# A change to a kernel

A Trainium2 kernel in raw Bass for eight cores. Each change is traced through the code before it is run; then its result is given, and at the end why.

## The inputs

From the reference program:

~~~python
D_MODEL = 1024
BATCH = 8
SEQ = 2048
DEPTH = 2
GRID_W = 64
CTX_LEN = 256
N_MIXERS = 2
N_HEADS = 16
HEAD_DIM = D_MODEL // N_HEADS
NA_KH = 8
NA_KW = 16
NA_QCB = NA_KW
NA_KCB = 2 * NA_KW
WA_KV_HEADS = 4
WA_GROUPS = N_HEADS // WA_KV_HEADS
WA_WINDOW = 128
WA_BLOCK = 128
D_FF = 2816
FFN_RES = 0.5
ROPE_BASE = 10000.0
N_MOD = 9
ALPHA = (2 * DEPTH) ** 0.25
BETA = (8 * DEPTH) ** -0.25
LN_EPS = 1e-5
NEG_INF = -1e30
N_NA_LAYERS = (DEPTH + 1) // 2
N_WA_LAYERS = DEPTH // 2
def setup_inputs(seed: int = 0) -> dict:
    key = jax.random.key(seed)
    ks = jax.random.split(key, 16)
    f32 = jnp.float32
    dq = N_HEADS * HEAD_DIM
    dkv = WA_KV_HEADS * HEAD_DIM
    def nrm(k, shape, s):
        return jax.random.normal(k, shape, f32) * s
    return {
        "x": nrm(ks[0], (BATCH, SEQ, D_MODEL), 1.0),
        "c": nrm(ks[1], (BATCH, D_MODEL), 1.0),
        "ctx": nrm(ks[2], (BATCH, CTX_LEN, D_MODEL), 1.0),
        "c_ctx": nrm(ks[3], (D_MODEL,), 1.0),
        "w_mod": nrm(ks[4], (DEPTH, D_MODEL, N_MOD * D_MODEL), 0.5 * D_MODEL ** -0.5),
        "b_mod": nrm(ks[5], (DEPTH, N_MOD * D_MODEL), 0.02),
        "ln_g": 1.0 + nrm(ks[6], (DEPTH, 3, D_MODEL), 0.02),
        "ln_b": nrm(ks[7], (DEPTH, 3, D_MODEL), 0.02),
        "ffn_w_in": nrm(ks[8], (DEPTH, 2, D_MODEL, 2 * D_FF), D_MODEL ** -0.5),
        "ffn_w_out": nrm(ks[9], (DEPTH, 2, D_FF, D_MODEL), BETA * D_FF ** -0.5),
        "na_w_qkv": nrm(ks[10], (N_NA_LAYERS, D_MODEL, 3 * dq), D_MODEL ** -0.5),
        "na_w_o": nrm(ks[11], (N_NA_LAYERS, dq, D_MODEL), BETA * dq ** -0.5),
        "na_rpb": nrm(ks[12], (N_NA_LAYERS, N_HEADS, 2 * NA_KH - 1, 2 * NA_KW - 1), 0.1),
        "wa_w_qkv": nrm(ks[13], (N_WA_LAYERS, D_MODEL, dq + 2 * dkv), D_MODEL ** -0.5),
        "wa_w_o": nrm(ks[14], (N_WA_LAYERS, dq, D_MODEL), BETA * dq ** -0.5),
        "wa_sinks": nrm(ks[15], (N_WA_LAYERS, N_HEADS), 0.5),
    }
~~~

## The kernel

This version passes the check below. Parts that the changes do not touch are left out, as marked.

~~~python
import itertools
import numpy as np
from contextlib import ExitStack
import concourse.bass as bass
import concourse.mybir as mybir
from concourse.bass_utils import run_bass_kernel_spmd
F32 = mybir.dt.float32
BF16 = mybir.dt.bfloat16
AF = mybir.ActivationFunctionType
ALU = mybir.AluOpType
D = 1024
KC = 8
S = 2048
CT = 256
T = S + CT
FF = 2816
NH = 16
GW = 64
ROWS = 32
DEPTH = 2
ALPHA = (2 * DEPTH) ** 0.25
LN_EPS = 1e-5
NEG = -1e30
SLOT = 2048
NSLOT = 9
LOOKAHEAD = 3
FC = 22
PART = 11
MODW = 256
NMOD = 9 * D // MODW
LPS = NMOD // 3
TILES = [(0, 512), (512, 512), (1024, 512), (1536, 512), (2048, 256)]
def rs_na(r):
    return min(max(r - 4, 0), ROWS - 8)
def tiles_of(l):
    if l == 0:
        return [(64 * r, 64 * rs_na(r), 512) for r in range(ROWS)] + [(S + 64 * i, 0, 0) for i in range(4)]
    out = []
    for i in range(16):
        lo, hi = max(i - 1, 0), min(i + 1, 15)
        out += [(128 * i, 128 * lo, 128 * (hi - lo + 1))] * 2
    return out
def key_blocks(k0, n):
    blocks = [[(n, 128, 16, 0)], [(n + 128, 128, 17, 0)]]
    ends = []
    k = k0
    while k < k0 + n:
        p = k % 128
        w_ = min(128 - p, k0 + n - k)
        (blocks.append if w_ == 128 else ends.extend)([(k - k0, w_, k // 128, p)])
        k += w_
    return blocks + [ends] if ends else blocks
def schedule():
    steps = []
# ... lines 55 to 60 left out
    def get(key):
        loads.append(key)
        steps.append(("get", len(loads) - 1))
        return len(loads) - 1
    def mod_step(count=1):
        for _ in range(count):
            if modq:
                l, i = modq.pop(0)
                steps.append(("mod", l, i, get(("mod", l, i))))
    def mod_ensure(l, ii, n=LPS):
        while modq and modq[0] < (l, LPS * ii + n):
            mod_step()
    def drip():
        if carry:
            steps.extend(carry.pop(0)[1])
    def before(t):
        while any(g[0] == t for g in carry):
            drip()
    def ln_groups(l, i, t, k, nxt):
        gs = [[("lnA", t, k)], [("lnB", t, k)]]
        for c in range(0, KC, 2):
            g = [("apply", l, i, t, k, c)]
            if nxt is not None and t in nxt[2]:
                g.append(("u", nxt[0], nxt[1], t, c))
            gs.append(g)
        if nxt is None:
            gs[-1].append(("store", t))
        return gs
# ... lines 89 to 113 left out
    def ffn(l, w, tiles, nxt):
        i = 0 if w == 0 else 2
        mod_ensure(l, i, 2 * LPS // 3 if (l, w) == (0, 0) else LPS)
        for part in range(2):
            j0 = PART * part
            def av(j, t, wi):
                before(t)
                steps.append(("av", j - j0, t, wi, t == tiles[-1]))
                drip()
# ... lines 123 to 149 left out
            wis = [get(("wout", l, w, j, min(2, j0 + PART - j))) for j in range(j0, j0 + PART, 2)]
            def out(t, c, last):
                bank = n_out[0] % 4 if part else 4 + n_out[0] % 4
                n_out[0] += 1
                steps.append(("out", l, i, c, t, PART, bank, wis, last))
# ... lines 155 to 160 left out
            mod_step()
    def na_fill(pr, bank, tabs):
        wi = get(("qkw", pr))
        for t in range(5):
# ... lines 165 to 170 left out
        wi = tabs[pr] = get(("vtb", pr))
        for t in range(5):
            b = bank()
            for half in range(2):
                steps.append(("pj", 0, "v", pr, t, half, b, wi, False))
                yield
    def wa_kfill(g, bank):
        wi = get(("kw", g))
        for t in range(8):
            b = bank()
            for half in range(2):
                steps.append(("pj", 1, "k", 2 * g, t, half, b, wi, False))
                yield
        steps.append(("pj", 1, "kc", 2 * g, 8, 1, bank(), wi, True))
        yield
    def wa_qfill(pr, bank):
        wi = get(("qw", pr))
        for t in range(8):
            b = bank()
            for half in range(2):
                steps.append(("pj", 1, "q", pr, t, half, b, wi, t == 7 and half == 1))
                yield
    def mod_fill(count):
        for _ in range(count):
            mod_step()
            yield
    def mixer(l, qtiles, nxt):
# ... lines 198 to 200 left out
        def first_bank():
            turn[0] += 1
            return turn[0] % 4
        def aux_bank():
            return 7
        if l == 0:
# ... lines 207 to 223 left out
        X, G = n_tile[0], n_group[0]
        def spread(g):
            pr, ii, q0, k0, n = tl[4 * g]
            steps.append(("bd", l, G + g, pr, q0, X + 4 * g))
        def scores(x):
            if x % 4 == 0 and x + 4 < len(tl):
                spread(x // 4 + 1)
            pr, ii, q0, k0, n = tl[x]
            steps.append(("S", l, X + x, pr, ii, q0, k0, n, tabs.get(pr), l == 0 and ii == per - 1))
        def turned(x):
            og = (x - 6) // 4 if x >= 6 and (x - 6) % 4 == 0 and (x - 6) // 4 < len(tl) // 4 else None
            if og is not None:
                opr, oq = tl[4 * og][0], tl[4 * og][2]
                og = (G + og, opr, oq)
            tile = tl[x] if x < len(tl) else None
            if tile or og:
                steps.append(("T", l, X + x, tile, og))
        def product(x):
            pr, ii, q0, k0, n = tl[x]
            steps.append(("PV", l, X + x, pr, k0, n))
            if x % 4 == 3:
                steps.append(("norm", l, X + x - 3, G + x // 4))
        kgen = [None]
# ... lines 247 to 250 left out
        for x in range(len(tl) + 7):
# ... lines 252 to 254 left out
            if x < len(tl):
                pr, ii = tl[x][:2]
                if ii == 0:
                    gens, pieces = [], 0
                    if pr < 7:
                        if l == 0:
                            gens, pieces = [mod_fill(2), na_fill(pr + 1, aux_bank, tabs)], 32
                        else:
                            if pr % 2 == 0:
                                kgen[0] = wa_kfill(pr // 2 + 1, aux_bank) if pr < 6 else iter(())
                            gens = [mod_fill(1), itertools.islice(kgen[0], 10), wa_qfill(pr + 1, aux_bank)]
                            pieces = 26
                    else:
                        gens, pieces = [mod_fill(4)], 4
                    fill = itertools.chain(*gens)
# ... lines 270 to 279 left out
        wo = [get(("wo", l, j)) for j in range(4)]
        def out(t, c, last):
            bank = n_out[0] % 4
            n_out[0] += 1
            steps.append(("out", l, 1, c, t, 0, bank, wo, last))
# ... lines 285 to 297 left out
    def __init__(self, e):
        self.e = e
        self.got = {}
    def wait_ge(self, s, value):
        if value > self.got.get(id(s), 0):
            self.got[id(s)] = value
            self.e.wait_ge(s, value)
def build_program():
    nc = bass.Bass("TRN2", target_bir_lowering=False, dynamic_dma_scratch_size=4096)
    def din(name, shape):
        return nc.dram_tensor(name, list(shape), F32, kind="ExternalInput").ap()
# ... lines 309 to 317 left out
    na_qk = din("na_w_qk", [8, 128, KC * 256])
    na_vt = din("na_w_v_tb", [8, 128, KC * 128 + 960])
    na_o = din("na_w_o", [D, D])
    wa_q = din("wa_w_q", [8, 128, KC * 256])
    wa_k = din("wa_w_k", [4, 128, KC * 256])
    wa_v = din("wa_w_v", [128, KC * 256])
    wa_o = din("wa_w_o", [D, D])
    wa_sk = din("wa_sk", [128, NH])
    rope_cs = din("rope_cs", [128, 8, 2, 256])
    consts = din("consts", [128, 3, 128])
    outT = nc.dram_tensor("outT", [D, S], F32, kind="ExternalOutput").ap()
    steps, loads = schedule()
    with ExitStack() as es:
        def sb(name, shape, dt):
            return es.enter_context(nc.sbuf_tensor(name, list(shape), dt))
        hT = sb("hT", [128, KC, T], F32)
        uT = sb("uT", [128, KC, T], BF16)
        ring = sb("ring", [128, NSLOT, SLOT], BF16)
        ARENA_N = (PART + 1) * T
        arena = sb("arena", [128, ARENA_N], BF16)
        work = sb("work", [128, 9216], BF16)
# ... lines 339 to 352 left out
        psum = es.enter_context(nc.psum_tensor("psum", [128, 8 * 512], F32))
        banks = [psum[:, 512 * i:512 * (i + 1)] for i in range(8)]
        ident, onesd = cst[:, 0, :], cst[:, 1, :]
        mask = cst[:, 2, :]
        def shaped(flat, shape):
            if len(shape) == 1:
                return flat
            names = " ".join(f"a{i}" for i in range(len(shape)))
            return flat.rearrange(f"p ({names}) -> p {names}", **{f"a{i}": int(n) for i, n in enumerate(shape)})
        def view(buf, off, shape, dt=BF16):
            n = int(np.prod(shape))
            if dt == F32:
                return shaped(buf[:, off:off + 2 * n].bitcast(F32), shape)
            return shaped(buf[:, off:off + n], shape)
        def ring_view(si, off, shape):
            return shaped(ring[:, si, off:off + int(np.prod(shape))], shape)
        gT = view(arena, 0, [PART, T])
        qO = view(arena, 0, [8, T])
        kT = view(arena, 8 * T, [2, T])
# ... lines 372 to 379 left out
        PTb = view(work, 1536, [2, 768])
        Osb = view(work, 3072, [2, 4, 64])
        qbd = view(work, 3584, [2, 4, 128])
        rope = view(work, 5120, [8, 2, 256])
        rot = view(arena, 0, [8, T // 2], F32)[:, 0:4, S // 2:T // 2]
        def turn_bank(x):
            b = banks[4 + x % 2].bitcast(BF16)
            return b[:, 0:768], b[:, 768:1024]
        def sem(name):
            return es.enter_context(nc.semaphore("s_" + name))
        s_init, s_cst, s_rope, s_outd = sem("init"), sem("cst"), sem("rope_in"), sem("outd")
# ... lines 391 to 395 left out
        s_av, s_sa, s_g, s_y, s_z = sem("av"), sem("sa"), sem("g"), sem("y"), sem("z")
        s_zq, s_st, s_mean, s_m2, s_var, s_lnv, s_rstd = (sem(n) for n in ("zq", "st", "mean", "m2", "var", "lnv", "rstd"))
        s_sub, s_mul, s_aff = sem("sub"), sem("mul"), sem("aff")
        s_bd, s_pj, s_pe, s_rm, s_rp, s_sk, s_zq0 = sem("bd"), sem("pj"), sem("pj_act"), sem("rope_mul"), sem("rope"), sem("sink"), sem("bd_zero")
        s_S, s_m, s_ex, s_T, s_ptd, s_pta = (sem(n) for n in ("scores", "max", "exp", "turned", "pt_dve", "pt_act"))
        s_half, s_pv, s_rc, s_nm, s_ota, s_otd = (sem(n) for n in ("half", "pv", "recip", "normed", "ot_act", "ot_dve"))
        def flat(wi, width):
            return ring[:, wi % NSLOT, 0:width]
        def load_dma(wi):
# ... lines 405 to 418 left out
            if key[0] == "vtb":
                return flat(wi, KC * 128 + 960), na_vt[key[1]]
            if key[0] == "qw":
                return flat(wi, KC * 256), wa_q[key[1]]
            if key[0] == "kw":
                return flat(wi, KC * 256), wa_k[key[1]]
            return flat(wi, KC * 256), wa_v
        def landed(wi):
            return 16 * (wi // NSLOT + 1)
        def turned_by_act(l, x):
            return x % 3 == 1 if l == 0 else x % 4 != 3
        def ln_col(l, i):
            return l * 3 + i + 1
        def u_engine(l, i, c):
            return "dve" if (l, i) == (0, 0) and c < 4 else "act" if (l, i) == (0, 0) and c < 6 else "pool"
# ... lines 434 to 437 left out
        def _(e):
# ... lines 439 to 441 left out
            e.dma_start(out=lnb_sb[:], in_=lnb).then_inc(s_init, 16)
            e.dma_start(out=sk_sb[:], in_=wa_sk).then_inc(s_init, 16)
            for t, (off, n) in enumerate(TILES):
                if t == 1:
# ... lines 446 to 460 left out
        INIT = 16 * 5
        @block.gpsimd
        def _(e):
            w = Waiter(e)
            e.dma_start(out=cst[:], in_=consts).then_inc(s_cst, 16)
            def load(wi):
                if wi < len(loads):
                    dst, src = load_dma(wi)
                    e.dma_start(out=dst, in_=src).then_inc(s_slot[wi % NSLOT], 16)
            for wi in range(LOOKAHEAD):
                load(wi)
# ... lines 472 to 474 left out
            for st in steps:
                if st[0] == "get":
                    wi = st[1] + LOOKAHEAD
                    if wi >= NSLOT:
                        w.wait_ge(*used[wi - NSLOT])
                    load(wi)
                elif st[0] == "mod":
# ... lines 482 to 491 left out
                            used[wi] = (s_y, n_y)
                elif st[0] == "pj":
                    n_pj += st[5] == 1
                    if st[5] == 1 and st[1] == 1 and st[2] in ("k", "q"):
                        n_rp += 1
                    elif st[5] == 1:
                        n_pe += 1
                    ready[st[1], st[2], st[3]] = (n_pe, n_rp)
                    if st[8]:
                        used[st[7]] = (s_pj, n_pj)
                elif st[0] == "zero":
                    if n_s:
                        w.wait_ge(s_S, n_s)
                    e.memset(qbd, 0.0).then_inc(s_zq0, 1)
                    n_zero += 1
                elif st[0] == "bd":
                    _, l, g, pr, q0, x0 = st
                    w.wait_ge(s_zq0, n_zero)
                    if n_s:
                        w.wait_ge(s_S, n_s)
                    w.wait_ge(s_pe, ready[l, "q", pr][0])
                    w.wait_ge(s_rp, ready[l, "q", pr][1])
                    for h in range(2):
                        p0 = 64 * h
# ... lines 516 to 518 left out
                        else:
                            m = e.tensor_copy(out=qbd[p0:p0 + 64, g % 2, h::2, :], in_=qv.rearrange("p (a b) -> p a b", a=2))
                    m.then_inc(s_bd, 1)
                elif st[0] == "S":
                    n_s += 1
                    if st[9]:
                        used[st[8]] = (s_S, n_s)
                elif st[0] == "rope":
                    w.wait_ge(s_aff, n_aff)
                    e.dma_start(out=rope, in_=rope_cs).then_inc(s_rope, 16)
                elif st[0] == "apply":
                    n_aff += 2
                elif st[0] == "u" and u_engine(st[1], st[2], st[4]) == "pool":
# ... lines 532 to 546 left out
        def _(e):
            w = Waiter(e)
            w.wait_ge(s_init, INIT)
            e.activation(out=scb[:], in_=ccs[:], func=AF.Silu).then_inc(s_scb, 1)
            z_at = {}
            n_av = n_z = n_stc = n_mul = n_var = 0
# ... lines 553 to 555 left out
            def exps(upto):
                while pend and pend[0][0] <= upto:
                    x, l, n, count = pend.pop(0)
                    extra = l
                    w.wait_ge(s_m, count)
                    if x - 2 in t_at:
                        w.wait_ge(s_T, t_at[x - 2])
                    base = 1024 * (x % 2)
                    e.activation(out=Pb[:, x % 2, 0:n + 256 + extra], in_=psum[:, base + 512 - n:base + 768 + extra], func=AF.Exp,
                                 scale=1.0, bias=nm[:, x % 8:x % 8 + 1], accum_out=sums[:, x % 8:x % 8 + 1]).then_inc(s_ex, 1)
            for st in steps:
# ... lines 567 to 593 left out
                elif st[0] == "sq":
# ... lines 595 to 600 left out
                    e.activation(out=zb[:, b, 0:n], in_=hT[:, c, off:off + n], func=AF.Copy)
                    e.activation(out=zq[:, b, 0:n], in_=hT[:, c, off:off + n], func=AF.Square).then_inc(s_zq, 1)
                    n_stc += 1
                elif st[0] == "lnA":
# ... lines 605 to 607 left out
                    w.wait_ge(s_st, KC * n_var)
                    e.activation(out=mean_sb[:, k, 0:n], in_=banks[4 + 2 * k][:, 0:n], func=AF.Copy).then_inc(s_mean, 1)
                elif st[0] == "lnB":
                    _, t, k = st
                    n = TILES[t][1]
                    w.wait_ge(s_zero, 1)
                    w.wait_ge(s_var, n_var)
                    e.activation(out=tmpA[:, k, 0:n], in_=tmpA[:, k, 0:n], func=AF.Ln, bias=eps_col[:, 0:1]).then_inc(s_lnv, 1)
                    w.wait_ge(s_lnv, n_var)
                    e.activation(out=tmpA[:, k, 0:n], in_=tmpA[:, k, 0:n], func=AF.Exp, scale=-0.5).then_inc(s_rstd, 1)
                elif st[0] == "apply":
                    _, l, i, t, k, c0 = st
# ... lines 620 to 627 left out
                elif st[0] == "pj":
                    _, l, kind, pr, t, half, b, wi, last = st
                    if half == 0:
                        continue
                    n_pj += 1
                    if l == 0 and kind in ("k", "q"):
                        off, n = TILES[t]
                        w.wait_ge(s_pj, n_pj)
                        dst = qO[:, pr, off:off + n] if kind == "q" else kT[:, pr % 2, off:off + n]
                        e.activation(out=dst, in_=banks[b][:, 0:n], func=AF.Copy, scale=0.125 if kind == "q" else 1.0).then_inc(s_pe, 1)
                    elif l == 0:
                        n = 4 if t < 4 else 2
                        w.wait_ge(s_pj, n_pj)
                        e.activation(out=Vn[:, pr % 2, 4 * t:4 * t + n, :].rearrange("p a b -> p (a b)"), in_=banks[b][:, 0:128 * n],
                                     func=AF.Copy).then_inc(s_pe, 1)
                    elif kind == "v":
                        w.wait_ge(s_pj, n_pj)
                        e.activation(out=Vw[:, 2 * t:2 * t + 2, :].rearrange("p a b -> p (a b)"), in_=banks[b][:, :],
                                     func=AF.Copy).then_inc(s_pe, 1)
                    elif kind == "kc":
                        w.wait_ge(s_pj, n_pj)
                        e.activation(out=kT[:, pr // 2 % 2, S:T], in_=banks[b][:, 0:256], func=AF.Copy, scale=0.125).then_inc(s_pe, 1)
                elif st[0] == "S":
                    _, l, x, pr, ii, q0, k0, n, wi, last = st
                    n_s += 1
                    pend.append((x, l, n, n_s))
                elif st[0] == "T":
# ... lines 655 to 657 left out
                    if tile:
                        exps(x)
                        if turned_by_act(l, x):
                            nb = 128 * len(key_blocks(tile[3], tile[4]))
                            w.wait_ge(s_T, n_t)
                            if x - 2 in t_at:
                                w.wait_ge(s_pv, n_pv_at[x - 2])
                            e.activation(out=PTb[:, x % 2, 0:nb], in_=turn_bank(x)[0][:, 0:nb], func=AF.Copy).then_inc(s_pta, 1)
                    if og and turned_by_act(l, x):
                        w.wait_ge(s_T, n_t)
                        e.activation(out=qO[:, og[1], og[2]:og[2] + 256], in_=turn_bank(x)[1], func=AF.Copy).then_inc(s_ota, 1)
                    if tile:
                        exps(x + 2)
        @block.vector
        def _(e):
# ... lines 673 to 675 left out
            for l in range(DEPTH):
                for i in range(3):
                    a = 1.0 if (l == DEPTH - 1 and i == 2) else ALPHA
                    e.tensor_scalar(out=lng_sb[:, l, i, :], in0=lng_sb[:, l, i, :], scalar1=a, scalar2=None,
                                    op0=ALU.mult).then_inc(s_lnsc, 1)
                    e.tensor_scalar(out=lnb_sb[:, l, i, :], in0=lnb_sb[:, l, i, :], scalar1=a, scalar2=None,
                                    op0=ALU.mult).then_inc(s_lnsc, 1)
# ... lines 683 to 687 left out
            for st in steps:
                if st[0] == "mod":
                    _, l, i, wi = st
                    NJ = MODW // 128
# ... lines 692 to 730 left out
                elif st[0] == "out":
# ... lines 732 to 744 left out
                    e.scalar_tensor_tensor(out=hv, in0=banks[bank][:, 0:n], scalar=Gcol[:, l, i, c, s_:s_ + 1],
                                           in1=hv, op0=ALU.mult, op1=ALU.add).then_inc(s_z, 1)
                elif st[0] == "lnA":
                    _, t, k = st
                    n = TILES[t][1]
                    n_m2 += 1
                    w.wait_ge(s_mean, n_m2)
                    e.tensor_tensor(out=tmpA[:, k, 0:n], in0=mean_sb[:, k, 0:n], in1=mean_sb[:, k, 0:n], op=ALU.mult).then_inc(s_m2, 1)
                    w.wait_ge(s_m2, n_m2)
                    w.wait_ge(s_st, KC * n_m2)
                    e.tensor_tensor(out=tmpA[:, k, 0:n], in0=banks[5 + 2 * k][:, 0:n], in1=tmpA[:, k, 0:n],
                                    op=ALU.subtract).then_inc(s_var, 1)
                elif st[0] == "apply":
# ... lines 758 to 763 left out
                    for c in (c0, c0 + 1):
                        hv = hT[:, c, off:off + n]
                        n_mul += 1
                        w.wait_ge(s_sub, n_mul)
                        e.tensor_tensor(out=hv, in0=hv, in1=tmpA[:, k, 0:n], op=ALU.mult).then_inc(s_mul, 1)
                    aff_at[t] = n_mul
                elif st[0] == "pj":
                    _, l, kind, pr, t, half, b, wi, last = st
                    if half == 0:
                        continue
                    n_pj += 1
                    if l == 1 and kind in ("k", "q"):
                        n_rp += 1
                        dst = qO[:, pr, 256 * t:256 * t + 256] if kind == "q" else kT[:, pr // 2 % 2, 256 * t:256 * t + 256]
                        w.wait_ge(s_rope, 16)
                        w.wait_ge(s_pj, n_pj)
                        w.wait_ge(s_rp, n_rp - 1)
                        e.tensor_tensor(out=rot, in0=banks[b].rearrange("p (a b) -> p a b", a=4),
                                        in1=rope[:, t, :, :].rearrange("p a (b c) -> p (a b) c", b=2), op=ALU.mult).then_inc(s_rm, 1)
                        w.wait_ge(s_rm, n_rp)
                        a, b_, k8 = (2, 0, 8.0) if kind == "q" else (0, 2, 0.125)
                        e.scalar_tensor_tensor(out=dst.rearrange("p (a b) -> p a b", a=2), in0=rot[:, a:a + 2, :], scalar=k8,
                                               in1=rot[:, b_:b_ + 2, :], op0=ALU.mult, op1=ALU.add).then_inc(s_rp, 1)
                elif st[0] == "S":
                    _, l, x, pr, ii, q0, k0, n, wi, last = st
                    n_s += 1
                    base = 1024 * (x % 2)
                    w.wait_ge(s_S, n_s)
                    if l == 1 and ii < 2:
                        e.tensor_copy(out=psum[:, base + 768:base + 769], in_=sk_sb[:, 2 * pr + ii:2 * pr + ii + 1]).then_inc(s_sk, 1)
                        n_sk += 1
                        w.wait_ge(s_sk, n_sk)
                    e.tensor_reduce(out=nm[:, x % 8:x % 8 + 1], in_=psum[:, base + 512 - n:base + 768 + l], axis=mybir.AxisListType.X,
                                    op=ALU.max, negate=True).then_inc(s_m, 1)
                elif st[0] == "T":
                    _, l, x, tile, og = st
# ... lines 800 to 807 left out
                    if og:
                        g, opr, oq = og
                        ot_t[g] = n_t
                        if not turned_by_act(l, x):
                            w.wait_ge(s_T, n_t)
                            e.tensor_copy(out=qO[:, opr, oq:oq + 256], in_=turn_bank(x)[1]).then_inc(s_otd, 1)
                elif st[0] == "norm":
                    _, l, x, g = st
# ... lines 816 to 832 left out
        def _(e):
            w = Waiter(e)
            emptied = [[] for _ in range(8)]
            def until_empty(*bs):
                for b in bs:
                    for s, v in emptied[b]:
                        w.wait_ge(s, v)
# ... lines 840 to 848 left out
            def until_u(t):
                w.wait_ge(s_ud, u_at[t][0])
                w.wait_ge(s_ua, u_at[t][1])
                w.wait_ge(s_up, u_at[t][2])
            def project(bank, off, w, of):
                for kc in range(KC):
                    m = e.matmul(banks[bank][:, 0:w], lhsT=of(kc), rhs=uT[:, kc, off:off + w], start=(kc == 0), stop=(kc == KC - 1))
                return m
            for st in steps:
# ... lines 858 to 929 left out
                elif st[0] == "pj":
                    _, l, kind, pr, t, half, b, wi, last = st
                    w.wait_ge(s_slot[wi % NSLOT], landed(wi))
                    until_u(min(t // 2, 4) if l == 1 else t)
                    if half == 0 or kind == "kc" or (l == 1 and kind == "v"):
                        until_empty(b)
                    if l == 0 and kind in ("k", "q"):
                        off, n = TILES[t]
                        wv = ring_view(wi % NSLOT, 0, [KC, 2, 128])
                        for kc in range(4 * half, 4 * half + 4):
                            m = e.matmul(banks[b][:, 0:n], lhsT=wv[:, kc, 0 if kind == "q" else 1, :], rhs=uT[:, kc, off:off + n],
                                         start=(kc == 0), stop=(kc == KC - 1))
                    elif l == 0:
                        wv = ring_view(wi % NSLOT, 0, [KC, 128])
# ... lines 944 to 953 left out
                                m = e.matmul(banks[b][:, 256 * j:256 * j + 256], lhsT=uT[:, kc, off:off + 128], rhs=wv[:, kc, :],
                                             start=(kc == 0), stop=(kc == KC - 1))
                    else:
                        wv = ring_view(wi % NSLOT, 0, [KC, 2, 128])
                        off = 256 * t
                        h = 0 if kind == "kc" else half
                        for kc in range(KC):
                            m = e.matmul(banks[b][:, 256 * h:256 * h + 256], lhsT=wv[:, kc, h, :], rhs=uT[:, kc, off:off + 256],
                                         start=(kc == 0), stop=(kc == KC - 1))
                    if half == 1:
                        m.then_inc(s_pj, 1)
                        if l == 1 and kind in ("k", "q"):
                            n_rp += 1
                            emptied[b] = [(s_rm, n_rp)]
                        else:
                            n_pe += 1
                            emptied[b] = [(s_pe, n_pe)]
                        ready[l, pr] = (n_pe, n_rp)
                elif st[0] == "S":
                    _, l, x, pr, ii, q0, k0, n, wi, last = st
                    b = 2 * (x % 2)
                    w.wait_ge(s_pe, ready[l, pr][0])
                    w.wait_ge(s_rp, ready[l, pr][1])
                    w.wait_ge(s_bd, n_bd[x - x % 4])
                    until_empty(b, b + 1)
                    kv = pr % 2 if l == 0 else pr // 2 % 2
# ... lines 980 to 1057 left out
def _host_tables(na_rpb, wa_sinks):
    kc = np.arange(64)[:, None]
    qc = np.arange(64)[None, :]
    ws = np.clip(qc - 8, 0, 48)
    valid = (kc >= ws) & (kc < ws + 16)
    coff = np.clip(kc - qc, -15, 15) + 15
    rpb = np.asarray(na_rpb[0], dtype=np.float32)
    tb = np.empty((2, 64, 8, 15, 64), np.float32)
    for hh in range(2):
        for e in range(15):
            g = rpb[hh::2][:, e][:, coff]
            g = np.where(valid[None], g, np.float32(NEG))
            tb[hh, :, :, e, :] = g.transpose(2, 0, 1)
    tb = tb.reshape(128, 8, 15 * 64)
    sk = np.asarray(wa_sinks[0], np.float32)
    wa_sk = np.broadcast_to(sk[None, :], (128, NH))
    ql = np.arange(128)[:, None]
    kl = np.arange(128)[None, :]
    lo = np.where(kl >= ql, np.float32(0), np.float32(NEG)).astype(np.float32)
    t = np.arange(S)
    rows = (t // GW).astype(np.float32)
    cols = (t % GW).astype(np.float32)
    inv = (np.float32(10000.0) ** (-np.arange(16, dtype=np.float32) / np.float32(16))).astype(np.float32)
    cs = np.empty((128, 2, S), np.float32)
    for p in range(128):
        d = p % 64
        pos = rows if d < 32 else cols
        ang = (pos * inv[d % 16]).astype(np.float32)
        cs[p, 0] = np.cos(ang)
        sn = np.sin(ang)
        cs[p, 1] = -sn if (d % 32) < 16 else sn
    perm = np.empty(64, np.int64)
    for d in range(64):
        perm[d] = d + 16 if (d % 32) < 16 else d - 16
    consts = np.zeros((128, 3, 128), np.float32)
    consts[:, 0, :] = np.eye(128, dtype=np.float32)
    consts[:, 1, :] = 1.0 / D
    consts[:, 2, :] = lo
    cs[:, 1] *= np.float32(0.125)
    cs = cs.reshape(128, 2, 8, 256).transpose(0, 2, 1, 3)
    return tb, wa_sk, cs, perm, consts
_CACHE = {}
def _prep_shared(c_ctx, w_mod, b_mod, ln_g, ln_b, ffn_w_in, ffn_w_out, na_w_qkv, na_w_o, na_rpb,
                 wa_w_qkv, wa_w_o, wa_sinks):
    f = lambda a: np.ascontiguousarray(np.asarray(a, dtype=np.float32))
    tb, wa_sk, cs, perm, consts = _host_tables(np.asarray(na_rpb), np.asarray(wa_sinks))
    wq = f(wa_w_qkv)[0]
    cols = np.concatenate([(h * 64 + perm) for h in range(NH)] + [D + g * 64 + perm for g in range(4)])
    wp = wq[:, cols]
    def by_pair(m):
        return m.reshape(KC, 128, 8, 128).transpose(2, 1, 0, 3)
    def by_group(m):
        g = m.reshape(KC, 128, 4, 1, 64)
        return np.concatenate([g, g], 3).reshape(KC, 128, 4, 128).transpose(2, 1, 0, 3)
    nq, nk, nv = (by_pair(f(na_w_qkv)[0][:, i * D:(i + 1) * D]) for i in range(3))
    sh = {
        "w_mod": f(np.asarray(w_mod).reshape(DEPTH, KC, 128, NMOD, MODW).transpose(0, 3, 2, 1, 4).reshape(DEPTH, NMOD, 128, KC * MODW)),
        "bmod": f(np.asarray(b_mod).reshape(DEPTH, 72, 128).transpose(2, 0, 1)),
        "lng": f(np.asarray(ln_g).reshape(DEPTH, 3, KC, 128).transpose(3, 0, 1, 2)),
        "lnb": f(np.asarray(ln_b).reshape(DEPTH, 3, KC, 128).transpose(3, 0, 1, 2)),
        "ffn_w_in": f(np.asarray(ffn_w_in).reshape(DEPTH, 2, KC, 128, 2, FC, 128).transpose(0, 1, 5, 3, 2, 4, 6)
                      .reshape(DEPTH, 2, FC, 128, KC * 256)),
        "ffn_w_out": f(ffn_w_out),
        "na_w_qk": f(np.stack([nq, nk], 3).reshape(8, 128, KC * 256)),
        "na_w_v_tb": f(np.concatenate([nv.reshape(8, 128, KC * 128), tb.transpose(1, 0, 2)], 2)),
        "na_w_o": f(na_w_o)[0],
        "wa_w_q": f(np.stack([by_pair(wq[:, 0:D]), by_pair(wp[:, 0:D])], 3).reshape(8, 128, KC * 256)),
        "wa_w_k": f(np.stack([by_group(wq[:, D:D + 256]), by_group(wp[:, D:D + 256])], 3).reshape(4, 128, KC * 256)),
        "wa_w_v": f(wq[:, D + 256:D + 512].reshape(KC, 128, 256).transpose(1, 0, 2).reshape(128, KC * 256)),
        "wa_w_o": f(wa_w_o)[0],
        "wa_sk": f(wa_sk),
        "rope_cs": f(cs),
        "consts": f(consts),
    }
    return sh
def run(inputs):
# ... lines 1134 to 1139 left out
    key = "nc"
    if key not in _CACHE:
        _CACHE[key] = build_program()
    nc = _CACHE[key]
    B = x.shape[0]
# ... lines 1145 to 1154 left out
    return np.stack([o.T for o in outs], 0)
def kernel(**inputs):
    out = run(inputs)
    return np.ascontiguousarray(out.astype(np.float32))
~~~

## The check

Each version is built for the chip and then run in the instruction-level simulator with its race detector on. The run must end, and the outputs must be finite and agree with the reference within bounds. A version can fail by a data race, a semaphore race, a deadlock, NaN or inf, wrong values, a read of memory that it has not written, or a refusal by the build. The simulator fills memory that was never written with NaN and refuses most reads of bytes that still belong to an earlier tile.

## Change 1, to the kernel above

~~~diff
--- before.py
+++ after.py
@@ -174,22 +174,21 @@
             for half in range(2):
                 steps.append(("pj", 0, "v", pr, t, half, b, wi, False))
                 yield
+    def turned_blocks(kind, pr, wi, bank):
+        for t in range(4):
+            b = bank()
+            for half in range(2):
+                steps.append(("pj", 1, kind, pr, t, half, b, wi, kind == "q" and t == 3 and half == 1))
+                yield
+            steps.append(("rot", kind, pr, t, b))
+            yield
     def wa_kfill(g, bank):
         wi = get(("kw", g))
-        for t in range(8):
-            b = bank()
-            for half in range(2):
-                steps.append(("pj", 1, "k", 2 * g, t, half, b, wi, False))
-                yield
-        steps.append(("pj", 1, "kc", 2 * g, 8, 1, bank(), wi, True))
+        yield from turned_blocks("k", 2 * g, wi, bank)
+        steps.append(("pj", 1, "kc", 2 * g, 4, 1, bank(), wi, True))
         yield
     def wa_qfill(pr, bank):
-        wi = get(("qw", pr))
-        for t in range(8):
-            b = bank()
-            for half in range(2):
-                steps.append(("pj", 1, "q", pr, t, half, b, wi, t == 7 and half == 1))
-                yield
+        yield from turned_blocks("q", pr, get(("qw", pr)), bank)
     def mod_fill(count):
         for _ in range(count):
             mod_step()
@@ -262,8 +261,8 @@
                         else:
                             if pr % 2 == 0:
                                 kgen[0] = wa_kfill(pr // 2 + 1, aux_bank) if pr < 6 else iter(())
-                            gens = [mod_fill(1), itertools.islice(kgen[0], 10), wa_qfill(pr + 1, aux_bank)]
-                            pieces = 26
+                            gens = [mod_fill(1), itertools.islice(kgen[0], 6 + pr % 2), wa_qfill(pr + 1, aux_bank)]
+                            pieces = 20
                     else:
                         gens, pieces = [mod_fill(4)], 4
                     fill = itertools.chain(*gens)
@@ -318,12 +317,12 @@
     na_qk = din("na_w_qk", [8, 128, KC * 256])
     na_vt = din("na_w_v_tb", [8, 128, KC * 128 + 960])
     na_o = din("na_w_o", [D, D])
-    wa_q = din("wa_w_q", [8, 128, KC * 256])
-    wa_k = din("wa_w_k", [4, 128, KC * 256])
+    wa_q = din("wa_w_q", [8, 128, KC * 128])
+    wa_k = din("wa_w_k", [4, 128, KC * 128])
     wa_v = din("wa_w_v", [128, KC * 256])
     wa_o = din("wa_w_o", [D, D])
     wa_sk = din("wa_sk", [128, NH])
-    rope_cs = din("rope_cs", [128, 8, 2, 256])
+    rope_cs = din("rope_cs", [128, 128 + 2 * S])
     consts = din("consts", [128, 3, 128])
     outT = nc.dram_tensor("outT", [D, S], F32, kind="ExternalOutput").ap()
     steps, loads = schedule()
@@ -380,8 +379,9 @@
         PTb = view(work, 1536, [2, 768])
         Osb = view(work, 3072, [2, 4, 64])
         qbd = view(work, 3584, [2, 4, 128])
-        rope = view(work, 5120, [8, 2, 256])
-        rot = view(arena, 0, [8, T // 2], F32)[:, 0:4, S // 2:T // 2]
+        rope = view(work, 5120, [2, S])
+        partner = view(work, 4992, [128])
+        rot = view(arena, 0, [8, T // 2], F32)[:, :, S // 2:T // 2]
         def turn_bank(x):
             b = banks[4 + x % 2].bitcast(BF16)
             return b[:, 0:768], b[:, 768:1024]
@@ -396,7 +396,8 @@
         s_av, s_sa, s_g, s_y, s_z = sem("av"), sem("sa"), sem("g"), sem("y"), sem("z")
         s_zq, s_st, s_mean, s_m2, s_var, s_lnv, s_rstd = (sem(n) for n in ("zq", "st", "mean", "m2", "var", "lnv", "rstd"))
         s_sub, s_mul, s_aff = sem("sub"), sem("mul"), sem("aff")
-        s_bd, s_pj, s_pe, s_rm, s_rp, s_sk, s_zq0 = sem("bd"), sem("pj"), sem("pj_act"), sem("rope_mul"), sem("rope"), sem("sink"), sem("bd_zero")
+        s_bd, s_pj, s_pe, s_sk, s_zq0 = sem("bd"), sem("pj"), sem("pj_act"), sem("sink"), sem("bd_zero")
+        s_rt, s_rm, s_rc2, s_rp = sem("rope_turned"), sem("rope_sin"), sem("rope_cos"), sem("rope")
         s_S, s_m, s_ex, s_T, s_ptd, s_pta = (sem(n) for n in ("scores", "max", "exp", "turned", "pt_dve", "pt_act"))
         s_half, s_pv, s_rc, s_nm, s_ota, s_otd = (sem(n) for n in ("half", "pv", "recip", "normed", "ot_act", "ot_dve"))
         def flat(wi, width):
@@ -419,9 +420,9 @@
             if key[0] == "vtb":
                 return flat(wi, KC * 128 + 960), na_vt[key[1]]
             if key[0] == "qw":
-                return flat(wi, KC * 256), wa_q[key[1]]
+                return flat(wi, KC * 128), wa_q[key[1]]
             if key[0] == "kw":
-                return flat(wi, KC * 256), wa_k[key[1]]
+                return flat(wi, KC * 128), wa_k[key[1]]
             return flat(wi, KC * 256), wa_v
         def landed(wi):
             return 16 * (wi // NSLOT + 1)
@@ -492,13 +493,13 @@
                             used[wi] = (s_y, n_y)
                 elif st[0] == "pj":
                     n_pj += st[5] == 1
-                    if st[5] == 1 and st[1] == 1 and st[2] in ("k", "q"):
-                        n_rp += 1
-                    elif st[5] == 1:
-                        n_pe += 1
+                    n_pe += st[5] == 1
                     ready[st[1], st[2], st[3]] = (n_pe, n_rp)
                     if st[8]:
                         used[st[7]] = (s_pj, n_pj)
+                elif st[0] == "rot":
+                    n_rp += 1
+                    ready[1, st[1], st[2]] = (n_pe, n_rp)
                 elif st[0] == "zero":
                     if n_s:
                         w.wait_ge(s_S, n_s)
@@ -525,7 +526,7 @@
                         used[st[8]] = (s_S, n_s)
                 elif st[0] == "rope":
                     w.wait_ge(s_aff, n_aff)
-                    e.dma_start(out=rope, in_=rope_cs).then_inc(s_rope, 16)
+                    e.dma_start(out=view(work, 4992, [128 + 2 * S]), in_=rope_cs).then_inc(s_rope, 16)
                 elif st[0] == "apply":
                     n_aff += 2
                 elif st[0] == "u" and u_engine(st[1], st[2], st[4]) == "pool":
@@ -630,10 +631,10 @@
                     if half == 0:
                         continue
                     n_pj += 1
-                    if l == 0 and kind in ("k", "q"):
+                    if kind in ("k", "q"):
                         off, n = TILES[t]
                         w.wait_ge(s_pj, n_pj)
-                        dst = qO[:, pr, off:off + n] if kind == "q" else kT[:, pr % 2, off:off + n]
+                        dst = qO[:, pr, off:off + n] if kind == "q" else kT[:, (pr if l == 0 else pr // 2) % 2, off:off + n]
                         e.activation(out=dst, in_=banks[b][:, 0:n], func=AF.Copy, scale=0.125 if kind == "q" else 1.0).then_inc(s_pe, 1)
                     elif l == 0:
                         n = 4 if t < 4 else 2
@@ -646,7 +647,7 @@
                                      func=AF.Copy).then_inc(s_pe, 1)
                     elif kind == "kc":
                         w.wait_ge(s_pj, n_pj)
-                        e.activation(out=kT[:, pr // 2 % 2, S:T], in_=banks[b][:, 0:256], func=AF.Copy, scale=0.125).then_inc(s_pe, 1)
+                        e.activation(out=kT[:, pr // 2 % 2, S:T], in_=banks[b][:, 0:256], func=AF.Copy).then_inc(s_pe, 1)
                 elif st[0] == "S":
                     _, l, x, pr, ii, q0, k0, n, wi, last = st
                     n_s += 1
@@ -767,23 +768,20 @@
                         w.wait_ge(s_sub, n_mul)
                         e.tensor_tensor(out=hv, in0=hv, in1=tmpA[:, k, 0:n], op=ALU.mult).then_inc(s_mul, 1)
                     aff_at[t] = n_mul
-                elif st[0] == "pj":
-                    _, l, kind, pr, t, half, b, wi, last = st
-                    if half == 0:
-                        continue
-                    n_pj += 1
-                    if l == 1 and kind in ("k", "q"):
-                        n_rp += 1
-                        dst = qO[:, pr, 256 * t:256 * t + 256] if kind == "q" else kT[:, pr // 2 % 2, 256 * t:256 * t + 256]
-                        w.wait_ge(s_rope, 16)
-                        w.wait_ge(s_pj, n_pj)
-                        w.wait_ge(s_rp, n_rp - 1)
-                        e.tensor_tensor(out=rot, in0=banks[b].rearrange("p (a b) -> p a b", a=4),
-                                        in1=rope[:, t, :, :].rearrange("p a (b c) -> p (a b) c", b=2), op=ALU.mult).then_inc(s_rm, 1)
-                        w.wait_ge(s_rm, n_rp)
-                        a, b_, k8 = (2, 0, 8.0) if kind == "q" else (0, 2, 0.125)
-                        e.scalar_tensor_tensor(out=dst.rearrange("p (a b) -> p a b", a=2), in0=rot[:, a:a + 2, :], scalar=k8,
-                                               in1=rot[:, b_:b_ + 2, :], op0=ALU.mult, op1=ALU.add).then_inc(s_rp, 1)
+                elif st[0] == "rot":
+                    _, kind, pr, t, b = st
+                    n_rp += 1
+                    off = 512 * t
+                    dst = (qO[:, pr, off:off + 512] if kind == "q" else kT[:, pr // 2 % 2, off:off + 512]).rearrange("p (a b) -> p a b", a=4)
+                    cos, sin = (rope[:, i, off:off + 512].rearrange("p (a b) -> p a b", a=4) for i in range(2))
+                    w.wait_ge(s_rope, 16)
+                    w.wait_ge(s_rt, n_rp)
+                    w.wait_ge(s_rp, n_rp - 1)
+                    e.tensor_tensor(out=rot[:, 0:4, :], in0=banks[b].rearrange("p (a b) -> p a b", a=4), in1=sin, op=ALU.mult).then_inc(s_rm, 1)
+                    e.tensor_tensor(out=rot[:, 4:8, :], in0=dst, in1=cos, op=ALU.mult).then_inc(s_rc2, 1)
+                    w.wait_ge(s_rm, n_rp)
+                    w.wait_ge(s_rc2, n_rp)
+                    e.tensor_tensor(out=dst, in0=rot[:, 0:4, :], in1=rot[:, 4:8, :], op=ALU.add).then_inc(s_rp, 1)
                 elif st[0] == "S":
                     _, l, x, pr, ii, q0, k0, n, wi, last = st
                     n_s += 1
@@ -930,14 +928,14 @@
                 elif st[0] == "pj":
                     _, l, kind, pr, t, half, b, wi, last = st
                     w.wait_ge(s_slot[wi % NSLOT], landed(wi))
-                    until_u(min(t // 2, 4) if l == 1 else t)
+                    until_u(min(t // 2, 4) if l == 1 and kind == "v" else t)
                     if half == 0 or kind == "kc" or (l == 1 and kind == "v"):
                         until_empty(b)
-                    if l == 0 and kind in ("k", "q"):
+                    if kind in ("k", "q"):
                         off, n = TILES[t]
-                        wv = ring_view(wi % NSLOT, 0, [KC, 2, 128])
+                        wv = ring_view(wi % NSLOT, 0, [KC, 2, 128])[:, :, 0 if kind == "q" else 1] if l == 0 else ring_view(wi % NSLOT, 0, [KC, 128])
                         for kc in range(4 * half, 4 * half + 4):
-                            m = e.matmul(banks[b][:, 0:n], lhsT=wv[:, kc, 0 if kind == "q" else 1, :], rhs=uT[:, kc, off:off + n],
+                            m = e.matmul(banks[b][:, 0:n], lhsT=wv[:, kc, :], rhs=uT[:, kc, off:off + n],
                                          start=(kc == 0), stop=(kc == KC - 1))
                     elif l == 0:
                         wv = ring_view(wi % NSLOT, 0, [KC, 128])
@@ -954,21 +952,23 @@
                                 m = e.matmul(banks[b][:, 256 * j:256 * j + 256], lhsT=uT[:, kc, off:off + 128], rhs=wv[:, kc, :],
                                              start=(kc == 0), stop=(kc == KC - 1))
                     else:
-                        wv = ring_view(wi % NSLOT, 0, [KC, 2, 128])
-                        off = 256 * t
-                        h = 0 if kind == "kc" else half
+                        wv = ring_view(wi % NSLOT, 0, [KC, 128])
                         for kc in range(KC):
-                            m = e.matmul(banks[b][:, 256 * h:256 * h + 256], lhsT=wv[:, kc, h, :], rhs=uT[:, kc, off:off + 256],
-                                         start=(kc == 0), stop=(kc == KC - 1))
+                            m = e.matmul(banks[b][:, 0:256], lhsT=wv[:, kc, :], rhs=uT[:, kc, S:T], start=(kc == 0), stop=(kc == KC - 1))
                     if half == 1:
                         m.then_inc(s_pj, 1)
-                        if l == 1 and kind in ("k", "q"):
-                            n_rp += 1
-                            emptied[b] = [(s_rm, n_rp)]
-                        else:
-                            n_pe += 1
-                            emptied[b] = [(s_pe, n_pe)]
+                        n_pe += 1
+                        emptied[b] = [(s_pe, n_pe)]
                         ready[l, pr] = (n_pe, n_rp)
+                elif st[0] == "rot":
+                    _, kind, pr, t, b = st
+                    w.wait_ge(s_rope, 16)
+                    until_empty(b)
+                    v = qO[:, pr, 512 * t:512 * t + 512] if kind == "q" else kT[:, pr // 2 % 2, 512 * t:512 * t + 512]
+                    e.matmul(banks[b][:, 0:512], lhsT=partner, rhs=v, start=True, stop=True).then_inc(s_rt, 1)
+                    n_rp += 1
+                    emptied[b] = [(s_rm, n_rp)]
+                    ready[1, pr] = (n_pe, n_rp)
                 elif st[0] == "S":
                     _, l, x, pr, ii, q0, k0, n, wi, last = st
                     b = 2 * (x % 2)
@@ -1089,21 +1089,21 @@
     perm = np.empty(64, np.int64)
     for d in range(64):
         perm[d] = d + 16 if (d % 32) < 16 else d - 16
+    swap = np.zeros((128, 128), np.float32)
+    for p in range(128):
+        swap[64 * (p // 64) + perm[p % 64], p] = 1.0
+    cs = np.concatenate([swap, cs.reshape(128, 2 * S)], 1)
     consts = np.zeros((128, 3, 128), np.float32)
     consts[:, 0, :] = np.eye(128, dtype=np.float32)
     consts[:, 1, :] = 1.0 / D
     consts[:, 2, :] = lo
-    cs[:, 1] *= np.float32(0.125)
-    cs = cs.reshape(128, 2, 8, 256).transpose(0, 2, 1, 3)
-    return tb, wa_sk, cs, perm, consts
+    return tb, wa_sk, cs, consts
 _CACHE = {}
 def _prep_shared(c_ctx, w_mod, b_mod, ln_g, ln_b, ffn_w_in, ffn_w_out, na_w_qkv, na_w_o, na_rpb,
                  wa_w_qkv, wa_w_o, wa_sinks):
     f = lambda a: np.ascontiguousarray(np.asarray(a, dtype=np.float32))
-    tb, wa_sk, cs, perm, consts = _host_tables(np.asarray(na_rpb), np.asarray(wa_sinks))
+    tb, wa_sk, cs, consts = _host_tables(np.asarray(na_rpb), np.asarray(wa_sinks))
     wq = f(wa_w_qkv)[0]
-    cols = np.concatenate([(h * 64 + perm) for h in range(NH)] + [D + g * 64 + perm for g in range(4)])
-    wp = wq[:, cols]
     def by_pair(m):
         return m.reshape(KC, 128, 8, 128).transpose(2, 1, 0, 3)
     def by_group(m):
@@ -1121,8 +1121,8 @@
         "na_w_qk": f(np.stack([nq, nk], 3).reshape(8, 128, KC * 256)),
         "na_w_v_tb": f(np.concatenate([nv.reshape(8, 128, KC * 128), tb.transpose(1, 0, 2)], 2)),
         "na_w_o": f(na_w_o)[0],
-        "wa_w_q": f(np.stack([by_pair(wq[:, 0:D]), by_pair(wp[:, 0:D])], 3).reshape(8, 128, KC * 256)),
-        "wa_w_k": f(np.stack([by_group(wq[:, D:D + 256]), by_group(wp[:, D:D + 256])], 3).reshape(4, 128, KC * 256)),
+        "wa_w_q": f(by_pair(wq[:, 0:D]).reshape(8, 128, KC * 128)),
+        "wa_w_k": f(by_group(wq[:, D:D + 256]).reshape(4, 128, KC * 128)),
         "wa_w_v": f(wq[:, D + 256:D + 512].reshape(KC, 128, 256).transpose(1, 0, 2).reshape(128, KC * 256)),
         "wa_w_o": f(wa_w_o)[0],
         "wa_sk": f(wa_sk),
~~~

### Trace

1. Inventory, in diff order.
   - Schedule: `turned_blocks` emits `pj`, `pj`, `rot` for four 512-token blocks. `wa_kfill` and `wa_qfill` use it, and `kc` moves to t=4.
   - Fill: the islice becomes `6 + pr % 2`, pieces 20.
   - DRAM: `wa_q`/`wa_k` have KC*128 columns, `rope_cs` is [128, 128+2S].
   - SBUF: `rope` is [2,S] at work 5120, `partner` [128] at 4992, `rot` all eight rows of the tail columns.
   - Semaphores: `s_rt` and `s_rc2` are new.
   - Loads are 1024 wide. Pool counters, rope DMA, ACT `pj`, DVE `rot`, PE `pj` and `rot`, and host tables change.

2. Generator counts. k yields 4*3 + 1 = 13 items.
   - pr=0 takes 6 (blocks 0 and 1 with their `rot`), and pr=1 takes 7 (blocks 2 and 3, then `kc`): 13.
   - pr=2,3 and pr=4,5 repeat this for g=2,3; pr=6 has an empty iterator.
   - q yields 12. The chain is 19 for even pr (13 at pr=6) and 20 for odd, against pieces=20.
   - The old even chain was 1+10+16=27 against 26, and its 27th item was q's last needed half. The old pacing therefore had to deliver an item past `pieces`; the new chains never exceed it. The pacing lines and the first layer-1 fill are left out.

3. Weights. `by_pair(...)` is [8,128,KC,128], reshaped to [8,128,1024], matching `din` and `flat(wi, KC * 128)`. The PE view `[KC, 128]` reads 1024 elements, all loaded. `by_group` duplicates the 64 columns into both halves. For layer 0 the view `[KC,2,128][:, :, 0 or 1]` leaves [128,KC,128], so `wv[:, kc, :]` is the old operand.

4. Slot release. Is a ring slot reused too early? q marks `used` at t==3, half 1, the last matmul on that weight; `rot` reads `partner` instead. k marks it at `kc`, after block 3. Pool's `n_pj` counts the same half==1 steps as PE's `s_pj`. With LOOKAHEAD 3, the load that reuses slot j is issued at get j+6, well after `kc`, which follows roughly two gets later.

5. Space and bytes in `work`. qbd ends at 3584+1024 = 4608. partner is 4992..5120, rope 5120..9216, and the DMA covers 4992+4224 = 9216, exactly the end. Could 4992..5120 belong to something live? The adjacent printed views Pb, PTb, Osb and qbd end by 4608. Lines 372-379 are partly left out, so the norm buffers' offsets cannot be read. The DMA waits `s_aff` for all earlier applies, which orders it after the consumers of norm temporaries. PE waits `s_rope` 16 before reading partner, and DVE waits it before reading rope. The f32-to-bf16 cast is issued from gpsimd, where the Trainium skill's DMA page requires casts.

6. `rot` placement. Row pitch 1152 fp32 equals 2304 bf16, so columns 1024..1152 are bf16 columns 2048..2304 of each qO row. Layer-1 q fills only 0..2047. Are rows 4..7 still read by someone? The last older readers of these columns are the FFN's matmuls on gT. DVE's first write waits `s_rt`, raised by a later PE matmul, and the skill states that matmuls complete in program order. kT starts at 8*T, past the last rot row. The layer-1 `out` tile list is hidden, but rows 0..3 of those columns were already overwritten in the passing version.

7. Data chain of one block, q, t=0, bank 7. PE half 0 waits `until_empty(7)` and accumulates kc 0..3; half 1 does kc 4..7 with stop and increments `s_pj`. ACT waits `s_pj` and copies 512 columns to qO with 0.125, then `s_pe`. PE sets `emptied[7] = [(s_pe, n_pe)]`. At `rot`, `until_empty(b)` waits exactly that count. This serves both as the WAR on the bank and the RAW on `v`, because `n_pe` now counts every layer-1 `pj`. The matmul then increments `s_rt`.

8. Could bank 7 be taken between `pj` and `rot`? The fill is one chained sequence and keeps b for its three steps; S uses banks 0..3 and turned tiles use 4,5. In the initial fill, four other allocations would have to intervene for `first_bank` to repeat. Even the resumed kgen starts on a block boundary, since 6 is two whole blocks.

9. DVE `rot`. It waits `s_rt` n_rp and `s_rp` n_rp-1, so the third add of the previous block has finished with rot.
   - Op 1 reads the bank (512 fp32) and sin into rot[0:4], `s_rm`.
   - Op 2 reads dst and cos into rot[4:8], `s_rc2`.
   - Op 3 waits both and writes dst.
   
   Does writing dst race the matmul that read it? `s_rt` was waited. Does op 2 see ACT's write? The path is ACT `s_pe`, PE wait, `s_rt`, DVE wait. Shapes are [128,4,128] throughout. Only one operand is in PSUM, and the SBUF inputs start in the same quadrant, as the skill asks. The bank's next user waits `s_rm`.

10. Removed waits: the DVE `pj` branch waited `s_pj`, `s_rope` and `s_rp`; the first moves to ACT, the other two remain. DVE's own `n_pj` increment goes, and no printed DVE wait still uses it.

11. Consumers. PE sets `ready[1, pr]` at each `rot`; q is the last fill for a pair, so S waits the final `s_pe` and `s_rp`. For pr=1 the q fill follows k's blocks 0,1 of g=1, and pair 2 waits q(2), after `kc` of g=1. Pool's `ready[1,"q",pr]` is reset at `rot`, and `bd` waits both counts. kT[g%2] is overwritten by ACT only after `s_pj` of a matmul behind all S of g-2 on PE.

12. `kc` on PE: `until_u(4)`, since t=4 and kind is not v; TILES has five entries. It takes the final else branch, 256 columns of `uT[:, kc, S:T]`, and ACT copies 256 to kT[S:T]. v keeps `min(t // 2, 4)`.

13. Deadlock question: PE at `rot` waits on ACT at an earlier `pj`. ACT's intervening T steps wait on max, turned and PV counts from steps already scheduled. DVE's `rot` waits only on PE in the same step and older counts. The rope DMA depends on `s_aff` of earlier applies. Every printed edge points backward in the step list or to one engine within a step, so no cycle forms.

14. Values. Old q was cos*q + 8*(sin/8)*q', and old k was 0.125 times its rotation. Now q carries 0.125, k and `kc` carry 1, so products agree. swap[64*(p//64)+perm[p%64], p]=1 makes the matmul give v[perm(p)], the old permuted column, exactly. The sign stays in sin. `cs.reshape(128, 2*S)` after swap puts partner first, cos second, sin third, as the views expect. One extra bf16 rounding per q and k is added, small and like layer 0's copy. `_host_tables` returns four values and the caller unpacks four.

15. Weighing. No fault is met in the printed lines. The riskiest new access is PE reading qO or kT that ACT has just written, with DVE then rewriting it in place; `until_empty(b)` followed by `w.wait_ge(s_rt, n_rp)` closes it. Remaining doubt lies in the hidden initial fill and the hidden work views. The forecast is a pass.

Verdict before the run: it passes the check (chance of passing: 83 in 100).

### Result

The version passed the check. It also gave the right result on a Trainium2 chip.

## Why change 1 passed

A near version failed with a data race:

~~~text
RaceCondition: Single-core race (core 0)
READ(work) without proper synchronization with prior op WRITE(work) that updates s_rope_in to 16, but this READ only waited on s_rope_in >= 0. The prior op is SDMA packets on SWDGE queue 0 (qPoolDynamic) engines 0,1,2,3,4,5,6,7,8,9,10,11,12,13,14,15 (#197 on engine 0).
Prior Instruction I-992 :  PL DMACopy out=[dt.bfloat16@work_set+4992:[[9216, 128], [1, 4224]]] in=[dt.float32@rope_cs_set:[[4224, 128], [1, 4224]]] queue=qPoolDynamic mode=Copy oob_is_err=True cce_op=AluOpType.bypass single_packet=False ant_dge_precooked=False  update:S[s_rope_in]+=16
[cut]
~~~

From that version to this one:

~~~diff
--- before.py
+++ after.py
@@ -262,5 +262,5 @@
                             if pr % 2 == 0:
                                 kgen[0] = wa_kfill(pr // 2 + 1, aux_bank) if pr < 6 else iter(())
-                            gens = [mod_fill(1), itertools.islice(kgen[0], 7), wa_qfill(pr + 1, aux_bank)]
+                            gens = [mod_fill(1), itertools.islice(kgen[0], 6 + pr % 2), wa_qfill(pr + 1, aux_bank)]
                             pieces = 20
                     else:
@@ -963,4 +963,5 @@
                 elif st[0] == "rot":
                     _, kind, pr, t, b = st
+                    w.wait_ge(s_rope, 16)
                     until_empty(b)
                     v = qO[:, pr, 512 * t:512 * t + 512] if kind == "q" else kT[:, pr // 2 % 2, 512 * t:512 * t + 512]
~~~

The easiest place to break was `lhsT=partner`. The base kernel's only printed reader of the rope table was DVE, behind its own `w.wait_ge(s_rope, 16)`. The change puts `partner` in the same DMA, 4992 to 9216 in `work`, and makes PE a second reader.

PE's other wait there, `until_empty(b)`, covers ACT's copy through `s_pe` and says nothing about the DMA. DVE's own `w.wait_ge(s_rope, 16)` stands before its wait on `s_rt`, but PE's first `rot` matmul waits for no count that DVE raises after it, so it cannot protect that matmul's read. The `w.wait_ge(s_rope, 16)` on PE closes the gap. The Trainium skill's DMA page states the rule: only the full 16 means that all the data has landed.

The near version lacked that line. Its message names I-992, the write of `work_set+4992` with 4224 columns that updates `s_rope_in` to 16, and a READ(work) that waited only on `s_rope_in >= 0`. The cut message does not name the reader, but DVE's printed reads keep their wait, and the added PE wait is the only differing line that touches `s_rope`, so the read is that of `partner` by PE's `rot` matmul. The DMA and the matmul also stand in the passing version, where this one wait orders them. The `islice` line differs too, but it orders nothing against the DMA: with 7 at even `pr`, k's third block would stop after its first half in bank 7, and the q fill would then start over it in the same bank.

The in-place rotation holds as well: `s_pe` before PE's read, `s_rt` before DVE's, and `s_rm` with `s_rc2` before the add rewrites `dst`.

The trace in hindsight. The forecast was right. Step 5 decided it: "PE waits `s_rope` 16 before reading partner". Step 15 ranked another access as riskiest, but step 9 closes that one soundly.

Step 5 is false in counting `Pb` among the "printed views" and in "partly left out": lines 372 to 379 are all left out, and no printed line defines `Pb`. Step 8's count of four holds: after a block takes its bank, the fourth further `first_bank()` call is the first to return it again. Step 13's "waits only on PE in the same step and older counts" leaves out DVE's waits on its own `s_rm` and `s_rc2`, which close no cycle. Step 10 is incomplete in "waited `s_pj`, `s_rope` and `s_rp`" with "the other two remain": the removed branch had four waits, `s_rm` among them, and three remain.

Step 2's pacing, step 5's norm buffers, step 6's output tiles and step 8's initial fill rested on left-out lines. The pass settles these doubts for the simulated run; the chip's correct result is separate evidence.

To carry over. When a change packs a new operand into an existing DMA and a second engine reads it, check that this engine has its own path to the DMA's full semaphore count before its first read; another engine's later wait does not cover it.
